# A change to a kernel

A Trainium2 kernel in raw Bass. Each change is traced through the code before it is run; then its result is given, and at the end why.

## The inputs

From the reference program:

~~~python
D_MODEL = 1024
BATCH = 1
SEQ = 256
DEPTH = 2
CTX_LEN = 256
GRID_W = 64
EPS = 1e-6
NA_HEADS = 8
NA_HEAD_DIM = 64
NA_WIDTH = NA_HEADS * NA_HEAD_DIM
NA_WIN_ROWS = 8
NA_WIN_COLS = 16
ROPE_THETA = 10000.0
ROT_HALF = NA_HEAD_DIM // 2
HG_HEADS = 4
HG_KEY_DIM = 128
HG_VAL_DIM = 128
HG_KEY_WIDTH = HG_HEADS * HG_KEY_DIM
HG_VAL_WIDTH = HG_HEADS * HG_VAL_DIM
HG_CHUNK = 64
GATE_FLOOR = 1e-30
IN_WIDTH = 3 * NA_WIDTH + 3 * HG_KEY_WIDTH + 2 * HG_VAL_WIDTH + 2 * D_MODEL
N_EXPERTS = 16
N_GROUPS = 4
EXPERTS_PER_GROUP = N_EXPERTS // N_GROUPS
TOP_K = 2
EXPERT_FF = 512
MASK_VALUE = -1e9
kernel_name = "hybrid_na_hgrn2_grouped_moe_dit"
_drawn_inputs = setup_inputs
def setup_inputs(seed: int = 0) -> dict:
    key = jax.random.key(seed)
    ks = jax.random.split(key, 24)
    D = D_MODEL
    def nrm(k, shape, scale):
        return jax.random.normal(k, shape, jnp.float32) * scale
    return {
        'x': nrm(ks[0], (BATCH, SEQ, D), 1.0),
        'c': nrm(ks[1], (BATCH, D), 1.0),
        'ctx': nrm(ks[2], (BATCH, CTX_LEN, D), 1.0),
        'c_ctx': nrm(ks[3], (D,), 1.0),
        'w_ada': nrm(ks[4], (DEPTH, D, 6 * D), 0.5 * D ** -0.5),
        'b_ada': nrm(ks[5], (DEPTH, 6 * D), 0.02),
        'norm1_g': 1.0 + nrm(ks[6], (DEPTH, D), 0.02),
        'w_in': nrm(ks[7], (DEPTH, D, IN_WIDTH), D ** -0.5),
        'na_rel_bias': nrm(ks[8], (DEPTH, NA_HEADS, 2 * NA_WIN_ROWS - 1, 2 * NA_WIN_COLS - 1), 0.1),
        'hg_lower_fwd': nrm(ks[9], (DEPTH, HG_KEY_WIDTH), 0.1),
        'hg_lower_bwd': nrm(ks[10], (DEPTH, HG_KEY_WIDTH), 0.1),
        'hg_norm_g': 1.0 + nrm(ks[11], (DEPTH, HG_VAL_DIM), 0.02),
        'w_na_o': nrm(ks[12], (DEPTH, NA_WIDTH, D), NA_WIDTH ** -0.5),
        'w_hg_o': nrm(ks[13], (DEPTH, HG_VAL_WIDTH, D), HG_VAL_WIDTH ** -0.5),
        'w_out': nrm(ks[14], (DEPTH, D, D), D ** -0.5),
        'norm2_g': 1.0 + nrm(ks[15], (DEPTH, D), 0.02),
        'w_router': nrm(ks[16], (D, N_EXPERTS), D ** -0.5),
        'router_bias': nrm(ks[17], (N_EXPERTS,), 0.01),
        'w_gate': nrm(ks[18], (DEPTH, N_EXPERTS, D, EXPERT_FF), D ** -0.5),
        'w_up': nrm(ks[19], (DEPTH, N_EXPERTS, D, EXPERT_FF), D ** -0.5),
        'w_down': nrm(ks[20], (DEPTH, N_EXPERTS, EXPERT_FF, D), EXPERT_FF ** -0.5),
        'final_g': 1.0 + nrm(ks[21], (D,), 0.02),
    }
def setup_inputs(seed=0):
    import zlib
    import numpy as np
    out = dict(_drawn_inputs(seed))
    spreads = {}
    factors = {'norm1_g': 3.862,
     'na_rel_bias': 6.673,
     'hg_lower_fwd': 5.843,
     'hg_lower_bwd': 8.0,
     'hg_norm_g': 4.19,
     'final_g': 7.61,
     'norm2_g': 3.032}
    for name, (base, spread) in spreads.items():
        noise = np.random.default_rng([zlib.crc32(name.encode()), seed]).standard_normal(out[name].shape)
        drawn = base * np.exp(spread * noise) if base else spread * noise
        out[name] = __import__('jax').numpy.asarray(drawn.astype(out[name].dtype))
    for name, factor in factors.items():
        out[name] = (out[name] * factor).astype(out[name].dtype)
    return out
~~~

## The kernel

This version passes the check below. Parts that the changes do not touch are left out, as marked.

~~~python
import itertools
import numpy as np
import concourse.bass as bass
from concourse import mybir
from contextlib import ExitStack
D = 1024
SEG = 256
TOK = 2 * SEG
DEPTH = 2
P = 128
KT = D // P
GRID_W = 64
# ... lines 13 to 21 left out
SLOTS = 4
SLOT = 4096
# ... lines 24 to 41 left out
def build(nc, A, out, stop=99):
# ... lines 43 to 46 left out
    def fixed(name, shape, dtype=f32, offset=None):
        size = int(np.prod(shape[1:])) * (1 if dtype == u8 else 4)
        where = at[0] if offset is None else offset
        if offset is None:
            at[0] += (size + 31) // 32 * 32
        return nc.alloc_sbuf_tensor_at(name, shape, dtype, offset=where)
    xT = fixed("xT", [P, KT, TOK])
    hT_at = at[0]
    hT = fixed("hT", [P, KT, TOK])
    ring_at = at[0]
    ring = fixed("ring", [P, SLOTS, SLOT])
    ring_lo = fixed("ring_lo", [P, SLOTS, SLOT], f32r, offset=ring_at)
    const = fixed("const", [P, C_N])
# ... lines 60 to 66 stand in the diff
    pick_expert = fixed("pick_expert", [P, N_EXPERTS])
    mod = fixed("mod", [P, DEPTH, 48, 2])
    gain1 = fixed("gain1", [P, DEPTH, KT, 2])
    gain2 = fixed("gain2", [P, DEPTH, KT, 2])
    lower = fixed("lower", [P, 2, DEPTH, HG_HEADS])
    upper = fixed("upper", [P, 2, DEPTH, HG_HEADS])
    lowtmp_at = at[0]
    lowtmp = fixed("lowtmp", [P, 8, 2, HG_HEADS])
    over_at = N_EXPERTS
    place = fixed("place", [P, 4, over_at + 3 * N_EXPERTS])
# ... lines 77 to 100 left out
    A0 = at[0]
    KB = 1024
# ... lines 103 to 113 left out
    pair = [fixed(f"pair{i}", [P, 2, 4, SEG], offset=(B0 + 24 * KB if i < 2 else ring_at + SPARE_LANE * SLOT * 4) + i % 2 * 8 * KB)
# ... lines 115 to 176 left out
    w_hi = [fixed("w_hi0", [P, SLOT], f32r, offset=hT_at), fixed("w_hi1", [P, SLOT], f32r, offset=A0 + 48 * KB)]
# ... lines 178 to 207 left out
    GATE, UP, DOWN = range(3)
    LANE = ((5, 1), (0, 3), (2, 4))
    LANES = SLOTS + 2
    slab_at = [ring_at + 16 * KB * i for i in range(SLOTS)] + [A0 + 92 * KB, A0 + 76 * KB]
    assert slab_at[4] + 16 * KB <= nc.sbuf_usable_end
    FIRST, AGAIN = (6, 7, 0, 1, 2, 3, 4, 5), tuple(range(LANES))
    LATE_ORDER = [(0, GATE), (0, UP)]
    for e in range(1, N_EXPERTS):
        LATE_ORDER += [(e, GATE), (e, UP), (e - 1, DOWN)]
    LATE_ORDER += [(N_EXPERTS - 1, DOWN)]
    narrow_at = slab_at[:SLOTS] + [B0, hT_at, A0 + 16 * KB, B0 + 16 * KB]
    narrow_slab = [fixed(f"narrow_slab{i}", [P, SLOT], offset=narrow_at[i]) for i in range(len(FIRST))]
# ... lines 220 to 225 stand in the diff
    feed_lo = [fixed(f"feed_lo{i}", [P, KT, DEALT], f32r, offset=A0 + 8 * KB * i + 4 * KB) for i in range(2)]
    feed_rows = [fixed(f"feed_rows{i}", [P, D], offset=A0 + 16 * KB + 4 * KB * i) for i in range(2)]
    y_out = [fixed(f"y_out{i}", [P, D], offset=A0 + 24 * KB + 4 * KB * i) for i in range(2)]
    hot = fixed("hot", [P, 2, 4, P], f32r, offset=A0 + 24 * KB)
    which = fixed("which", [P, 4, 2, N_EXPERTS], offset=A0 + 28 * KB)
    which_x = fixed("which_x", [P, 4, 2, N_EXPERTS], offset=A0 + 28 * KB + 512)
    which_tok = fixed("which_tok", [P, 4, 2, N_EXPERTS], f32r, offset=A0 + 29 * KB)
    numbered = fixed("numbered", [P, P], offset=A0 + 30 * KB)
    f_silu = fixed("f_silu", [P, FF], offset=A0 + 32 * KB)
# ... lines 235 to 246 left out
    names = """const_loaded vec_loaded x_loaded tables_loaded skew_stored bias_loaded out_stored psum_ready side_ready blanks_ready cond_ready
        pick2_ready ada_row ada_mod
        lower_ready square_ready square_added norm_std normed_ready h_ready q_ready
# ... lines 250 to 259 left out
        rows_there0 rows_there1 y_stored0 y_stored1 row_of_ready tok_there0 tok_there1 tok_there2 tok_there3
        tok_scaled tok_joined tok_turned tok_added rows_back back_hi back_lo
        chunk_high chunk_low row_over way_high way_low tile_high tile_low head_high head_low
        dve_chain""".split()
    with ExitStack() as ctx:
        sem = {n: ctx.enter_context(nc.semaphore(n)) for n in names}
        slot_full = [ctx.enter_context(nc.semaphore(f"slot_full{i}")) for i in range(len(FIRST))]
        bank = [ctx.enter_context(nc.psum_tensor(f"bank{i}", [P, 512], f32)) for i in range(8)]
        block = ctx.enter_context(nc.Block())
        loads, lane = [], []
# ... lines 270 to 275 stand in the diff
        for l in range(DEPTH):
            if l == 1:
                loads += ada_loads[16:20]
# ... lines 279 to 291 stand in the diff
                    loads += [("ahead", i) for i in range(SLOTS)]
                    lane += range(SLOTS)
                keys = [("moe", ph, e, k) for e, k in (LATE_ORDER if ph == 2 else [(e, k) for e in range(n) for k in range(3)])]
                loads += keys
                turn = (None, tuple(range(SLOTS)), FIRST, AGAIN)[ph]
                lane += [LANE[k][e % 2] if ph == 0 else turn[n % len(turn)] for n, (_, _, e, k) in enumerate(keys)]
        def slot(key):
            return ring[:, lane[slot_of(key)], :]
        def full(key):
            n = slot_of(key)
            return slot_full[lane[n]], 16 * lane[:n + 1].count(lane[n])
        def loads_before(ph):
            b = slot_of(("moe", ph, 0, 0))
            counts = [lane[:b].count(i) for i in range(len(FIRST))]
            assert len(set(counts[:SLOTS])) == 1
            return counts
        def last_in(n):
            return max(m for m in range(n) if lane[m] == lane[n])
        ready, reader, last_use, spent = {}, {}, {}, {}
        in_bank = [None] * 8
        counts = {}
        slot_spent = {}
# ... lines 314 to 319 left out
        def is_ready(key):
            return sem[ready[key][2]], ready[key][1]
        def result(key):
            return bank[ready[key][0]]
# ... lines 324 to 376 left out
        def expert_slab(e, kind):
            i = LANE[kind][e % 2]
            return slab[i], slab_lo[i], (slot_full[i], 16 * (loads_before(0)[i] + e // 2 + 1))
        def half_of(e, kind):
            return high[GATE if (e, kind) == (N_EXPERTS - 1, DOWN) else kind]
        PAIRED = 12
        def squares_before(count):
            return KT * count + (KT if count > 2 else 0)
        def sums_before(count):
            return (KT - 1) * count - (KT - 1 - PAIRED // 2 if count > 2 else 0)
        def stds_before(count):
            return count + (1 if count > 2 else 0)
        def after(engine, name, count):
            if count > 0:
                engine.wait_ge(sem[name], count)
        def swing(l, u):
# ... lines 393 to 403 stand in the diff
        pairs_before = (0, len(pairs_of(0)))
        def rows(hp, all_segs):
            return slice(4 * hp, 4 * hp + 4) if all_segs else slice(4 * hp + 1, 4 * hp + 4, 2)
        def slot_low(key):
            return ring_lo[:, lane[slot_of(key)], :]
        def chunk_of(x, k, at):
            return x.rearrange("p (k n) -> p k n", k=k)[:, :, at * P:(at + 1) * P]
        def near_chunk(l, n):
            key = ("in", l, 4 + n // 4)
            return key, chunk_of(slot(key), KT, n % 4), chunk_of(slot_low(key), KT, n % 4), near_hi[n % 2]
        def row_home(s, k):
            return query_row[k % 4] if s == 3 else values_row[k % 4] if s == 2 else hgate_row[k % 7] if s == 7 else row_hi[(0, 1, 2, 3, 4, 0, 1, 2)[k]]
        def near_row(l, s, k):
            key = ("in", l, s)
            whole, low = [x.rearrange("p (k n) -> p k n", k=KT)[:, k, :] for x in (slot(key), slot_low(key))]
# ... lines 419 to 438 left out
        def gate_chunk(l, n):
            br, d = n // KT, n % KT
            key = ("in", l, (8, 10)[br] + d // 4)
            return key, chunk_of(slot(key), KT, d % 4), chunk_of(slot_low(key), KT, d % 4), (gate_hi, late_gate_hi)[l][n % 2]
        def way_chunk(l, n):
            br, d = n // KT, n % KT
            key = (("nao", "hgo")[br], l)
            return key, chunk_of(slot(key), 4, d), chunk_of(slot_low(key), 4, d), (way_hi, late_way_hi)[l][n % 2]
        def out_chunk(l, d):
            key = ("out", l, d // 4)
            return key, chunk_of(slot(key), KT, d % 4), chunk_of(slot_low(key), KT, d % 4), (out_hi, late_gate_hi)[l][d % 2]
# ... lines 450 to 472 left out
        def _(pe):
            def open_bank(key, who, side=False, at=None):
                if at is not None:
                    b = at
                    jobs[0] += 1
                    ready[key] = (b, jobs[0], "psum_ready")
                elif side:
                    b = 6 + sides[0] % 2
                    sides[0] += 1
                    ready[key] = (b, sides[0], "side_ready")
                else:
# ... lines 484 to 486 left out
                    ready[key] = (b, jobs[0], "psum_ready")
                if in_bank[b] is not None:
                    pe.wait_ge(*read_by(in_bank[b]))
                in_bank[b] = key
                counts[who] = counts.get(who, 0) + 1
                reader[key] = (who, counts[who])
                return bank[b]
            pe.wait_ge(sem["const_loaded"], 16)
            pe.wait_ge(sem["cond_ready"], 1)
            def ada_rows(n, at=None):
# ... lines 497 to 503 stand in the diff
                    jobs[0] += 1
                    ready[key] = (ready[key][0], jobs[0], "psum_ready")
                o = bank[ready[key][0]]
                a = COND_AT - 2 * (n - first)
                for k in range(KT):
                    r = 32 * (k % 4)
                    mm = T.matmul(o[r:r + 32, :], cond[:, k, a:a + 32], w[:, k, :], start=(n == first and k < 4),
                                  stop=(n + 1 == end and k >= 4))
                mm.then_inc(sem["psum_ready"], 1)
                slot_spent[slot_of(ada_loads[n])] = (sem["psum_ready"], jobs[0])
            def ada_turn(n):
                g = ada_group(n)[0]
                o = open_bank(("adaT", g), "ada_mod")
                pe.wait_ge(*read_by(("ada", g)))
                if g == 0:
                    pe.wait_ge(sem["pick2_ready"], 2)
                for j in range(4):
                    mm = T.matmul(o[:, 8 * j:8 * j + 8], adarow[:, g % 2, j * P:(j + 1) * P], pick2[:],
                                  start=True, stop=True)
                mm.then_inc(sem["psum_ready"], 1)
# ... lines 524 to 536 left out
            def tokens_by_halves(l, s, who, hi, lo, there=None):
                outs = [open_bank(("in", l, s, t), who) for t in range(4)]
                for k in range(KT):
                    key, _, w_low, w_high = near_row(l, s, k)
                    pe.wait_ge(sem["way_high"], way_no(l, s, k))
                    for x, name in ((hi, "tile_high"), (lo, "tile_low")):
                        if there is not None:
                            pe.wait_ge(sem[name], there + k + 1)
# ... lines 545 to 552 left out
                slot_spent[slot_of(key)] = (sem["psum_ready"], jobs[0])
            def features_by_halves(l, s, who, hi, lo, there=None, first=0):
                outs = [open_bank(("in", l, s, c), who) for c in range(4)]
                for k in range(KT):
                    key, _, w_low, w_high = near_row(l, s, k)
                    pe.wait_ge(sem["way_high"], way_no(l, s, k))
                    for x, name in ((hi, "tile_high"), (lo, "tile_low")):
                        if there is not None:
                            pe.wait_ge(sem[name], there + k + 1)
# ... lines 562 to 570 left out
                slot_spent[slot_of(key)] = (sem["psum_ready"], jobs[0])
# ... lines 572 to 576 left out
            for l in range(DEPTH):
# ... lines 578 to 581 left out
                if l == 0:
                    mean_square(("ms", l, 0), 0, 0)
                    spread_rstd(0, 0)
                    for n in range(4):
                        ada_rows(n)
                    ada_turn(3)
                pe.wait_ge(*full(("in", l, 3)))
                if l == 0:
                    features_by_halves(0, 3, "q_ready", whole(early_hi), whole(early_lo), 0)
                w = slot(("in", l, 3)).rearrange("p (k n) -> p k n", k=KT)
                outs = [open_bank(("in", l, 3, c), "q_ready") for c in range(4)] if l else []
                for k in range(KT if l else 0):
                    pe.wait_ge(sem["h_ready"], KT * 2 * l + k + 1)
# ... lines 595 to 599 left out
                if l:
                    slot_spent[slot_of(("in", l, 3))] = (sem["psum_ready"], jobs[0])
                for n in range(8):
# ... lines 603 to 617 left out
                    if n % 4 == 3:
                        slot_spent[slot_of(key)] = (sem["psum_ready"], jobs[0])
# ... lines 620 to 624 left out
                def project_beside(first, end):
                    for m in range(first, end):
                        s, c, k = m // 32, m // 8 % 4, m % 8
                        w = slot(("in", l, s)).rearrange("p (k n) -> p k n", k=KT)
                        a = lo if s == 0 else 0
                        if m % 32 == 0:
                            pe.wait_ge(*full(("in", l, s)))
# ... lines 632 to 637 left out
                        if m % 32 == 31:
                            slot_spent[slot_of(("in", l, s))] = (sem["side_ready"], sides[0])
# ... lines 640 to 671 left out
                slot_spent[slot_of(("in", l, 5))] = (sem["psum_ready"], jobs[0])
# ... lines 673 to 687 left out
                if l == 0:
                    ada_rows(4)
                    ada_rows(5)
# ... lines 691 to 700 left out
                if l == 0:
                    ada_turn(5)
# ... lines 703 to 706 left out
                for p in range(per + 4):
# ... lines 708 to 739 left out
                    if m is not None:
                        ada_rows(m, 7)
                    m = beside_pair(l, p - 1)
                    if ends_group(m):
                        ada_turn(m)
# ... lines 745 to 752 left out
                def wide_gates():
                    for n in range(16):
# ... lines 755 to 766 left out
                        if d % 4 == 3:
                            slot_spent[slot_of(key)] = (sem["psum_ready"], jobs[0])
# ... lines 769 to 787 left out
                        if d == KT - 1:
                            slot_spent[slot_of(key)] = (sem["psum_ready"], jobs[0])
# ... lines 790 to 792 left out
                def wide_out():
                    chunks, tiles = chunks_before[l] + 8 + 16, tiles_before[l] + 2 * KT
                    for d in range(KT):
# ... lines 796 to 822 left out
                        if d % 4 == 3:
                            slot_spent[slot_of(key)] = (sem["psum_ready"], jobs[0])
# ... lines 825 to 854 left out
                for k in range(KT):
                    pe.wait_ge(sem["h_ready"], KT * (2 * l + 1) + k + 1)
# ... lines 857 to 859 left out
                for t in range(2 * (l > 0), 4):
                    for half in range(2):
                        o = open_bank(("rows", l, t, half), ("rows_kept", "hrow_ready")[l])
                        for j in range(4):
                            mm = T.transpose(o[:, j * P:(j + 1) * P], hT[:, 4 * half + j, t * P:(t + 1) * P], ident)
                        mm.then_inc(sem["psum_ready"], 1)
                    if t == 2 * (l > 0):
                        pe.wait_ge(*read_by(("route", l)))
                        o = open_bank(("scores", l), "scores_ready")
                        for x in range(2 * (l > 0), 4):
# ... lines 870 to 875 stand in the diff
                pe.wait_ge(sem["blanks_ready"], 3)
                T.matmul(o[:, first * N_EXPERTS:5 * N_EXPERTS], later, chosen_and_blank[:, first:5, :], start=True, stop=False)
                for t in range(first, 4):
                    mm = T.matmul(o[:, (t + 1) * N_EXPERTS:5 * N_EXPERTS], ones,
                                  chosen[:, t, :].unsqueeze(1).to_broadcast([P, 4 - t, N_EXPERTS]), start=False, stop=(t == 3))
# ... lines 881 to 886 stand in the diff
                    for n in range(8):
# ... lines 888 to 893 stand in the diff
                if l == 1:
                    pe.wait_ge(sem["hrow_ready"], 4)
                def dealt_experts():
                    def turn_rows(e):
                        pe.wait_ge(sem[f"rows_there{e % 2}"], 16 * (e // 2 + 1 + e % 2))
                        for half in range(2):
                            after(pe, "feed_low", 2 * (e - 1) + half + 1)
                            for j in range(4):
                                d = 4 * half + j
# ... lines 903 to 929 left out
                    def down(e):
                        w = half_of(e, DOWN)[:].rearrange("p (k n) -> p k n", k=4)
                        low = expert_slab(e, DOWN)[1][:].rearrange("p (k n) -> p k n", k=4)
# ... lines 933 to 953 left out
                    for e in range(N_EXPERTS):
# ... lines 955 to 957 left out
                        by_high(e, UP)
                        by_low(e, UP)
# ... lines 960 to 965 left out
                def join_tokens():
                    def add_squares(sg, ks):
                        for k in ks:
# ... lines 969 to 971 left out
                            if n < PAIRED:
                                if k % 2:
                                    continue
# ... lines 975 to 1113 left out
                def narrow_experts(ph):
                    filled = loads_before(ph)
                    def weights(i, e, g):
                        m = LATE_ORDER.index((e, g)) if ph == 2 else 3 * e + g
                        turn = FIRST if ph == 2 else AGAIN
                        at = turn[m % len(turn)]
                        full_at = 16 * (filled[at] + m // len(turn) + 1)
# ... lines 1121 to 1247 left out
                for ph in ((1,), (2, 3))[l]:
                    for m in range(3 * phases[ph][1]):
                        e, kind = LATE_ORDER[m] if ph == 2 else (m // 3, m % 3)
                        name, k = spent_by[l][kind]
                        slot_spent[slot_of(("moe", ph, 0, 0)) + m] = total(ph, None, name, e, k)
                if l == 0:
                    pe.wait_ge(sem["y_kept"], 2 * N_EXPERTS)
                    pe.wait_ge(*total(1, None, "x_added", phases[1][1] - 1, 4))
                    for n in range(16, 20):
                        ada_rows(n, 4)
                    join_tokens()
                    ada_turn(19)
                    continue
# ... lines 1261 to 1270 left out
        def _(sp):
# ... lines 1272 to 1274 left out
            def source(key):
                if key[0] == "ada":
                    return A["w_ada"][key[1], :, key[2] * 512:(key[2] + 1) * 512].rearrange("(k p) n -> p k n", p=P), KT
                if key[0] == "in":
                    return A["w_in"][key[1], :, key[2] * 512:(key[2] + 1) * 512].rearrange("(k p) n -> p k n", p=P), KT
                if key[0] == "out":
                    return A["w_out"][key[1], :, key[2] * 512:(key[2] + 1) * 512].rearrange("(k p) n -> p k n", p=P), KT
                return A["w_na_o" if key[0] == "nao" else "w_hg_o"][key[1]].rearrange("(k p) n -> p k n", p=P), 4
            def fill(n):
                src, k = source(loads[n])
                sp.dma_start(ring[:, lane[n], :].rearrange("p (k n) -> p k n", k=k), src)\
                    .then_inc(slot_full[lane[n]], 16)
            flat = [A[w].rearrange("l e (p k) n -> (l e) p k n", p=P) for w in ("w_gate", "w_up", "w_down")]
            def fill_first(m):
                at, (e, kind) = FIRST[m % len(FIRST)], LATE_ORDER[m]
                sp.dma_start(narrow_slab[at][:].rearrange("p (k n) -> p k n", k=(KT, KT, 4)[kind]), flat[kind][N_EXPERTS + e])\
                    .then_inc(slot_full[at], 16)
            for n in range(SLOTS):
                fill(n)
            sp.dma_start(levmask_f[:], A["levmask"]).then_inc(sem["tables_loaded"], 16)
            sp.dma_start(router[:, :, 0:N_EXPERTS], A["w_router"].rearrange("(k p) n -> p k n", p=P)).then_inc(sem["tables_loaded"], 16)
            n = SLOTS
            for l in range(DEPTH):
                base = slot_of(("moe", 2 * l, 0, 0))
# ... lines 1299 to 1305 stand in the diff
                        sp.wait_ge(*is_ready(("o", l, HG_HEADS - 1)))
                        sp.wait_ge(sem["skew_stored"], 16 * 4 * NA_HEADS * DEPTH)
                        sp.dma_start(bias_skew[:].rearrange("p h q c -> p (h q c)"), skew_table[l]).then_inc(sem["bias_loaded"], 16)
                    if loads[n] == ("in", 0, 0):
                        for layer, r, h in itertools.product(range(DEPTH), range(4), range(NA_HEADS)):
                            src = A["rel_bias_reversed"]
                            skew = bass.AP(src.tensor, ((layer * NA_HEADS + h) * 15 + 7 - r) * 31 + 15 + 1 - GRID_W,
                                           [[1, GRID_W], [31, 4], [1, GRID_W]])
                            at = (h * 2 + r // 2) * 4 * GRID_W
                            sp.dma_start(skew_table[layer, 64 * (r % 2):64 * (r % 2) + 64, at:at + 4 * GRID_W]
                                         .rearrange("p (a c) -> p a c", a=4), skew).then_inc(sem["skew_stored"], 16)
                    if loads[n] == ("in", 1, 11):
                        sp.wait_ge(sem["og_ready"], 8)
                        for m in range(2):
                            fill_first(m)
# ... lines 1321 to 1327 stand in the diff
                    src = flat[m % 3][expert] if isinstance(expert, int) else flat[m % 3][expert, :, :, :]
                    to = ring[:, s, :] if l == 0 else narrow_slab[s][:]
                    sp.dma_start(to.rearrange("p (k n) -> p k n", k=k), src).then_inc(slot_full[s], 16)
                def fill_spent(ph, i, e, m):
                    name, k = spent_by[l][(m - (SLOTS, LANES)[l]) % 3]
                    sp.wait_ge(*total(ph, i, name, e + (m - (SLOTS, LANES)[l]) // 3, k))
                def fill_slab(e, kind):
                    to, _, (there, _) = expert_slab(e, kind)
                    sp.dma_start(to[:].rearrange("p (k n) -> p k n", k=(KT, KT, 4)[kind]), flat[kind][e])\
                        .then_inc(there, 16)
                def store_y(e):
# ... lines 1339 to 1346 stand in the diff
                            sp.wait_ge(sem["merged_ready"], 16)
                        else:
                            sp.wait_ge(sem["h_ready"], 2 * KT)
                        fill_slab(e, kind)
                    def refill(e, kind, over, count):
                        if e + 2 < N_EXPERTS:
                            sp.wait_ge(sem[over], count)
                            fill_slab(e + 2, kind)
                        elif LANE[kind][e % 2] < SLOTS:
                            sp.wait_ge(sem[over], count)
                            fill(first_after[LANE[kind][e % 2]])
                    first_after = {i: slot_of(ada_loads[16 + i]) for i in range(SLOTS)}
                    for e in range(-1, N_EXPERTS):
                        if e >= 0:
                            refill(e, UP, "up_over", e + 1)
                        if e + 1 < N_EXPERTS:
                            refill(e + 1, GATE, "gate_over", e + 2)
                        if e >= 0:
                            refill(e, DOWN, "down_over", 2 * e + 2)
                            if e + 1 < N_EXPERTS:
                                store_y(e)
                else:
                    for m in range(2, 3 * N_EXPERTS):
# ... lines 1370 to 1374 left out
                        elif at < SLOTS:
                            sp.wait_ge(*slot_spent[last_in(base + m)])
# ... lines 1377 to 1383 left out
                with sp.If(crowded > dealt_first[l]):
# ... lines 1385 to 1395 left out
                    if l == 0:
                        for m in sorted(first_after.values()):
                            sp.wait_ge(*slot_spent[last_in(m)])
# ... lines 1399 to 1405 left out
                n = slot_of(("moe", 2 * l + 1, 0, 0)) + 3 * phases[2 * l + 1][1] + (SLOTS if l == 0 else 0)
            if stop <= 30:
                for i in range(LANES):
                    sp.wait_ge(slot_full[i], 16 * lane[:n].count(i))
                sp.wait_ge(sem["x_loaded"], 16)
                sp.wait_ge(sem["tables_loaded"], 32)
            if stop > 30:
                for b in range(4):
                    sp.wait_ge(sem[("h_ready", "normed_ready")[b % 2]], KT * 4 + b // 2 + 1)
# ... lines 1415 to 1418 left out
        def _(act):
# ... lines 1420 to 1426 left out
            def ada_keep(n):
                g = ada_group(n)[0]
                act.wait_ge(*is_ready(("ada", g)))
                if g >= 2:
                    act.wait_ge(*is_ready(("adaT", g - 2)))
                S.activation(adarow[:, g % 2, :], result(("ada", g))[:, :], ACT.Copy).then_inc(sem["ada_row"], 1)
# ... lines 1433 to 1455 left out
            def modulate(count, lo, gain, shift, behind=None):
                for k in range(KT):
# ... lines 1458 to 1462 left out
                    op.then_inc(sem["h_ready"], 1)
# ... lines 1464 to 1472 left out
            for l in range(DEPTH):
# ... lines 1474 to 1477 left out
                if l == 0:
                    norm(("ms", 0, 0), 0, 0, None)
                    ada_keep(3)
                def near_high(n):
# ... lines 1482 to 1484 left out
                    if n % 4 == 0:
                        act.wait_ge(*full(key))
# ... lines 1487 to 1489 left out
                def row_high(s, k):
                    key, w, _, high = near_row(l, s, k)
                    if k == 0:
                        act.wait_ge(*full(key))
# ... lines 1494 to 1502 left out
                def tile_high(k):
                    act.wait_ge(sem["h_ready"], KT * 2 * l + k + 1)
# ... lines 1505 to 1582 left out
                while extra:
# ... lines 1584 to 1599 left out
                if l == 0:
                    ada_keep(5)
# ... lines 1602 to 1618 left out
                def gate_high(n):
# ... lines 1620 to 1622 left out
                    if n % 4 == 0:
                        act.wait_ge(*full(key))
# ... lines 1625 to 1627 left out
                def way_high(n):
# ... lines 1629 to 1631 left out
                    if n % KT == 0:
                        act.wait_ge(*full(key))
# ... lines 1634 to 1636 left out
                def out_high(d):
# ... lines 1638 to 1640 left out
                    if d % 4 == 0:
                        act.wait_ge(*full(key))
# ... lines 1643 to 1683 left out
                for p in range(per + 2):
# ... lines 1685 to 1708 left out
                    if ends_group(m):
                        ada_keep(m)
# ... lines 1711 to 1750 left out
                def dealt_experts():
                    def split_high(e, kind):
                        w, _, there = expert_slab(e, kind)
                        act.wait_ge(*there)
                        if half_of(e, kind) is high[kind]:
                            after(act, ("gate_over", "up_over", "down_over")[kind], e * (2 if kind == DOWN else 1))
# ... lines 1757 to 1765 left out
                                         bank[2 + half][:, 0:4 * DEALT], ACT.Copy).then_inc(sem["feed_high"], 1)
                    def make_silu(e):
                        act.wait_ge(sem["gate_over"], e + 1)
                        after(act, "act_made", e)
                        S.activation(f_silu[0:DEALT, :], bank[0][0:DEALT, :], ACT.Silu).then_inc(sem["silu_made"], 1)
                    def keep_y(e):
                        if e >= 2:
                            act.wait_ge(sem[f"y_stored{e % 2}"], 16 * (e // 2))
                        for half in range(2):
# ... lines 1775 to 1782 stand in the diff
                    for e in range(N_EXPERTS):
                        if e + 1 < N_EXPERTS:
                            keep_feed(e + 1)
                        if e + 1 < N_EXPERTS:
                            split_high(e, DOWN)
                            split_high(e + 1, UP)
                        act.wait_ge(sem["turned_act"], e + 1)
                        after(act, "down_over", 2 * e)
                        S.activation(f_acts_hi[:].rearrange("p k c -> p (k c)"), bank[5][:, 0:4 * DEALT], ACT.Copy)\
# ... lines 1792 to 1796 left out
                        elif e + 1 < N_EXPERTS:
                            split_high(e + 1, DOWN)
# ... lines 1799 to 1802 left out
                def join_tokens():
                    ada_keep(19)
# ... lines 1805 to 1930 left out
            if stop > 30:
# ... lines 1932 to 1942 left out
                for b in (0, 2):
# ... lines 1944 to 1948 left out
                    op.then_inc(sem["h_ready"], 1)
        @block.gpsimd
        def _(pool):
            for l in range(DEPTH):
# ... lines 1953 to 1990 left out
                if l:
                    continue
# ... lines 1993 to 2018 left out
        def _(dve):
# ... lines 2020 to 2047 left out
            def ada_mod(n):
                g, first, end = ada_group(n)
                size = end - first
                dve.wait_ge(*is_ready(("adaT", g)))
                b = vec[:, VEC_BADA + 4 * first:VEC_BADA + 4 * end]\
                    .rearrange("p (i j) -> p i j", j=4).unsqueeze(3).to_broadcast([P, size, 4, 2])
                got = result(("adaT", g))[:, 0:32].rearrange("p (j i c) -> p i j c", j=4, c=2)[:, 0:size]
                to = mod[:].rearrange("p l m c -> p (l m) c")[:, 4 * first:4 * end, :]
                V.tensor_tensor(to.rearrange("p (i j) c -> p i j c", j=4), got, b, ALU.add).then_inc(sem["ada_mod"], 1)
                for l, at in ((0, 3), (0, 9), (1, 3), (1, 9)):
                    if first <= 12 * l + at < end:
                        gain, at_scale, at_g = ((gain1, KT, VEC_N1), (gain2, 4 * KT, VEC_N2))[at // 9]
                        dve.wait_ge(sem["ada_mod"], g + 1)
                        w = vec[:, at_g + KT * l:at_g + KT * (l + 1)].unsqueeze(2).to_broadcast([P, KT, 2])
                        link(V.scalar_tensor_tensor(gain[:, l], mod[:, l, at_scale:at_scale + KT, :], 1.0, w,
                                                    ALU.add, ALU.mult))
# ... lines 2064 to 2074 left out
            def norm(count, lo, behind=None):
                dve.wait_ge(*is_ready(("rstd", count)))
                rstd = result(("rstd", count))
                for k in range(KT):
                    if k >= 2:
                        dve.wait_ge(sem["h_ready"], KT * count + k - 1)
# ... lines 2081 to 2092 left out
            for n in (3,):
# ... lines 2094 to 2096 left out
                ada_mod(n)
# ... lines 2098 to 2103 left out
            for l in range(DEPTH):
# ... lines 2105 to 2124 left out
                if l == 1:
                    ada_mod(19)
# ... lines 2127 to 2218 left out
                def collect(hp, unit, u):
                    lev = unit - 1
                    for h in range(2):
                        if lev > LEVELS:
# ... lines 2223 to 2225 left out
                            continue
# ... lines 2227 to 2317 left out
                for p in range(per + 5):
                    if l == 0 and p == 1:
                        ada_mod(5)
# ... lines 2321 to 2328 left out
                    if ends_group(m):
                        ada_mod(m)
# ... lines 2331 to 2373 left out
                def wide_gates():
# ... lines 2375 to 2381 left out
                    for n in range(16):
                        merge(n)
                        gate_low(n + 2)
                        if n > KT:
                            merged_low(n - 1 - KT)
                        way_low(n + 2)
                        if 1 <= n <= HG_HEADS:
                            scale_head(n - 1)
                        if n == 6:
                            for h in range(4):
                                dve.wait_ge(sem["head_high"], 8 * l + 4 + h + 1)
                                low_half(oh_lo[:, h, lo:], oh[:, h, lo:], oh_high(l, h), "head_low")
                        if n >= 14:
# ... lines 2395 to 2401 stand in the diff
                    op.then_inc(sem["pick2_ready"], 1)
                for d in range(KT):
                    dve.wait_ge(*is_ready(("out", l, d)))
                    add_scaled(result(("out", l, d)), l, d, 2 * KT, lo).then_inc(sem["x_updated"], 1)
                    if d:
                        add_square(2 * l + 1, d - 1, lo)
                    out_low(d + 2)
                add_square(2 * l + 1, KT - 1, lo)
                if stop <= 10 * l + 5:
# ... lines 2411 to 2438 left out
                pl = place[:, t0:4, 0:N_EXPERTS]
                def route_to_slots():
# ... lines 2441 to 2458 left out
                    dve.wait_ge(*is_ready(("place", l)))
                    before = result(("place", l))[:, 0:4 * N_EXPERTS].rearrange("p (t e) -> p t e", e=N_EXPERTS)
# ... lines 2461 to 2466 left out
                    V.tensor_reduce(crowd[:], result(("place", l))[:, 4 * N_EXPERTS:5 * N_EXPERTS], AX.X, ALU.max)
# ... lines 2468 to 2487 left out
                def route_by_expert():
# ... lines 2489 to 2504 left out
                    dve.wait_ge(*is_ready(("place", l)))
                    link(V.scalar_tensor_tensor(pl, result(("place", l))[:, t0 * N_EXPERTS:4 * N_EXPERTS]
# ... lines 2507 to 2510 left out
                    link(V.tensor_reduce(crowd[:], result(("place", l))[:, 4 * N_EXPERTS:5 * N_EXPERTS], AX.X, ALU.max))
# ... lines 2512 to 2517 left out
                def dealt_experts():
                    def split_low(e, kind):
                        w, low, _ = expert_slab(e, kind)
                        dve.wait_ge(sem[("gate_high", "up_high", "down_high")[kind]], e + 1)
                        V.tensor_tensor(low[:], w[:], half_of(e, kind)[:].bitcast(f32), ALU.subtract)\
                         .then_inc(sem[("gate_low", "up_low", "down_low")[kind]], 1)
                    def keep_feed(e):
                        for half in range(2):
                            a = slice(4 * half, 4 * half + 4)
                            dve.wait_ge(sem["feed_high"], 2 * e + half + 1)
                            V.tensor_tensor(feed_lo[e % 2][:, a, :].rearrange("p k c -> p (k c)"), bank[2 + half][:, 0:4 * DEALT],
# ... lines 2529 to 2536 stand in the diff
                        if e + 1 < N_EXPERTS:
                            keep_feed(e + 1)
                        dve.wait_ge(sem["silu_made"], e + 1)
                        dve.wait_ge(sem["up_over"], e + 1)
                        after(dve, "turned_act", e)
                        V.tensor_tensor(dealt(f_acts[0:DEALT, :], 4), in_turn(bank[1][0:DEALT, :], 4), in_turn(f_silu[0:DEALT, :], 4), ALU.mult).then_inc(sem["act_made"], 1)
                        if e + 1 < N_EXPERTS:
                            split_low(e, DOWN)
                        dve.wait_ge(sem["act_high"], e + 1)
# ... lines 2546 to 2548 left out
                        if e + 1 < N_EXPERTS:
                            split_low(e + 1, UP)
                        if e + 2 < N_EXPERTS:
                            split_low(e + 2, GATE)
                        elif e + 1 < N_EXPERTS:
                            split_low(e + 1, DOWN)
# ... lines 2555 to 2637 left out
                def narrow_experts(ph):
                    def pick_group(i, e, own):
                        dve.wait_ge(*total(ph, i, "cols_gathered", e - 1, 1))
                        for n in range(1 if own else 4):
# ... lines 2642 to 2646 left out
                            op = V.tensor_tensor(to, (numbers.unsqueeze(1) if own else numbers).to_broadcast(wide),
                                                 place[:, t0:4, at_e].unsqueeze(3 if own else 2).to_broadcast(wide),
# ... lines 2649 to 2707 left out
                with dve.If(crowded > dealt_first[l]):
                    count = phases[2 * l + 1][1]
                    first, at_place, at_weight = phases[2 * l + 1][0], (place_over, place)[l], (weight_over, weight)[l]
# ... lines 2711 to 2808 left out
~~~

## The check

Each version is built for the chip and then run in the instruction-level simulator with its race detector on. The run must end, and the outputs must be finite and agree with the reference within bounds. A version can fail by a data race, a semaphore race, a deadlock, NaN or inf, wrong values, a read of memory that it has not written, or a refusal by the build. The simulator fills memory that was never written with NaN and refuses most reads of bytes that still belong to an earlier tile.

## Change 1, to the kernel above

~~~diff
--- before.py
+++ after.py
@@ -60,7 +60,7 @@
     levmask = fixed("levmask", [P, LEVELS, P], u8)
     vec = fixed("vec", [P, VEC_N])
     router = fixed("router", [P, KT, 32])
-    ADA_GROUPS = ((0, 4), (4, 6), (6, 10), (10, 14), (14, 16), (16, 20), (20, 24))
+    ADA_GROUPS = ((0, 4), (4, 6), (6, 10), (14, 16), (10, 14), (16, 20), (20, 24))
     COND_AT = 6
     cond = fixed("cond", [P, KT, COND_AT + 32])
     pick2 = fixed("pick2", [P, 8])
@@ -220,6 +220,7 @@
     slab = [fixed(f"slab{i}", [P, SLOT], offset=slab_at[i]) for i in range(LANES)]
     slab_lo = [fixed(f"slab_lo{i}", [P, SLOT], f32r, offset=slab_at[i]) for i in range(LANES)]
     high = [fixed(f"high{i}", [P, SLOT], f32r, offset=(A0 + 44 * KB, A0 + 60 * KB, hT_at)[i]) for i in range(3)]
+    gap_slab = [fixed(f"gap_slab{i}", [P, SLOT], offset=A0 + (44 + 16 * i) * KB) for i in range(2)]
     square_late = fixed("square_late", [P, 2 * KT, SEG], offset=A0)
     hrow = fixed("hrow", [P, 4, D], offset=A0)
     feed_hi = [fixed(f"feed_hi{i}", [P, KT, DEALT], f32r, offset=A0 + 8 * KB * i) for i in range(2)]
@@ -270,6 +271,7 @@
         order = (2, 0, 3, 1)
         def slot_of(key):
             return loads.index(key)
+        GAP_LANES = (6, 7, 6, 7)
         ada_loads = [("ada", l, s) for l in range(DEPTH) for s in range(12)]
         loads += ada_loads[0:4]
         lane += order
@@ -279,13 +281,16 @@
                 lane += range(SLOTS)
             loads += [("in", l, s) for s in (3, 4, 5, 6, 0, 1, 2, 7)]
             turn = [0, 1, 2, 3, 0, 1, 3, 0]
-            loads += ada_loads[4:16] if l == 0 else ada_loads[20:24]
-            turn += [1, 2, 3, 1, 2, 0, 3, 1, 2, 0, 3, 1] if l == 0 else [1, 2, 3, 1]
+            loads += ada_loads[4:10] + ada_loads[14:16] if l == 0 else ada_loads[20:24]
+            turn += [1, 2, 3, 1, 2, 0, 3, 1] if l == 0 else [1, 2, 3, 1]
             loads += [("in", l, 8), ("nao", l), ("in", l, 9), ("hgo", l), ("in", l, 10), ("in", l, 11)]
             turn += [2, 3, 0, 1, 2, 3]
             loads += [("out", l, 0), ("out", l, 1)]
             turn += [0, 2]
             lane += [order[x] for x in turn]
+            if l == 0:
+                loads += ada_loads[10:14]
+                lane += GAP_LANES
             assert len(set(lane.count(i) for i in range(SLOTS))) == 1, [lane.count(i) for i in range(4)]
             for ph, n in ((2 * l, N_EXPERTS), (2 * l + 1, (OVER_ROUNDS, 3)[l] * N_EXPERTS)):
                 if ph == 1:
@@ -393,11 +398,14 @@
             return (4, 5) if l == 0 else (4 + u % 2,)
         def ada_group(n):
             return next((g, a, b) for g, (a, b) in enumerate(ADA_GROUPS) if a <= n < b)
+        def ada_place(n):
+            gap = {10: slab[LANE[UP][1]], 11: gap_slab[0], 12: gap_slab[1], 13: slab[LANE[DOWN][1]]}
+            return gap[n][:] if n in gap else slot(ada_loads[n])
         def ends_group(n):
             return n is not None and n + 1 == ada_group(n)[2]
         def beside_pair(l, p):
             if l == 0:
-                return 6 + p if 0 <= p < 10 else None
+                return {0: 6, 2: 7, 4: 8, 6: 9, 8: 14, 10: 15}.get(p)
             return 19 + p if 1 <= p <= 4 else None
         def pairs_of(l):
             return [(j, q) for j in range(NA_HEADS // 2) for sg in segs_of[l] for q in (2 * sg, 2 * sg + 1)]
@@ -497,7 +505,7 @@
                 g, first, end = ada_group(n)
                 key = ("ada", g)
                 pe.wait_ge(*full(ada_loads[n]))
-                w = slot(ada_loads[n]).rearrange("p (k n) -> p k n", k=KT)
+                w = ada_place(n).rearrange("p (k n) -> p k n", k=KT)
                 if n == first:
                     open_bank(key, "ada_row", at=at)
                 else:
@@ -870,6 +878,8 @@
                             mm = T.matmul(o[:, x * N_EXPERTS:(x + 1) * N_EXPERTS], scores_t[l][:, x * P:(x + 1) * P],
                                           pick_expert[:], start=True, stop=True)
                         mm.then_inc(sem["psum_ready"], 1)
+                if l == 0:
+                    ada_rows(10)
                 o = open_bank(("place", l), "place_ready")
                 pe.wait_ge(sem["chosen_ready"], l + 1)
                 first = 2 * (l > 0)
@@ -881,6 +891,8 @@
                 mm.then_inc(sem["psum_ready"], 1)
                 if l == 1:
                     x_as_rows(0)
+                else:
+                    ada_rows(11)
                 if l == 0:
                     o = open_bank(("slots", l), "slots_kept")
                     pe.wait_ge(sem["slots_hot"], 1)
@@ -888,6 +900,9 @@
                         mm = T.matmul(o[:, 0:N_EXPERTS], hot[:, n % 2, n // 2, :], which_tok[:, n // 2, n % 2, :],
                                       start=(n == 0), stop=(n == 7))
                     mm.then_inc(sem["psum_ready"], 1)
+                    ada_rows(12)
+                    ada_rows(13)
+                    ada_turn(13)
                 for b in range(main_banks[0]):
                     pe.wait_ge(*read_by(in_bank[b]))
                 tiles = list(range(2 * (l > 0), 4))
@@ -1299,7 +1314,8 @@
                 if l == 1:
                     for t in range(4):
                         sp.wait_ge(sem[f"tok_there{t}"], 32)
-                while n < base:
+                gap_loads = slot_of(ada_loads[10]) if l == 0 else base
+                while n < gap_loads:
                     if last_in(n) not in slot_spent:
                         break
                     if loads[n] == ada_loads[(6, 22)[l]]:
@@ -1321,7 +1337,7 @@
                     sp.wait_ge(*slot_spent[last_in(n)])
                     fill(n)
                     n += 1
-                if n < base or ("place", l) not in ready:
+                if n < gap_loads or ("place", l) not in ready:
                     break
                 def fill_expert(m, expert):
                     s, k = m % (SLOTS, LANES)[l], (KT, KT, 4)[m % 3]
@@ -1339,8 +1355,28 @@
                     sp.wait_ge(sem["y_kept"], 2 * e + 2)
                     sp.dma_start(expert_table[e * DEALT:(e + 1) * DEALT, :], y_out[e % 2][0:DEALT, :]).then_inc(sem[f"y_stored{e % 2}"], 16)
                 if l == 0:
+                    def fill_gap(n):
+                        there, count = full(ada_loads[n])
+                        if n >= 12:
+                            sp.wait_ge(there, count - 16)
+                        sp.dma_start(ada_place(n).rearrange("p (k n) -> p k n", k=KT), source(ada_loads[n])[0]).then_inc(there, 16)
                     for e, kind in ((0, GATE), (0, UP), (1, GATE), (0, DOWN), (1, UP), (1, DOWN)):
                         i = LANE[kind][e]
+                        if (e, kind) == (1, UP):
+                            sp.wait_ge(*slot_spent[max(m for m in range(base) if lane[m] == i)])
+                            fill_gap(10)
+                            sp.wait_ge(*is_ready(("out", 0, KT - 1)))
+                            fill_gap(11)
+                            fill_gap(12)
+                            sp.wait_ge(sem["h_ready"], 2 * KT)
+                            fill_gap(13)
+                            sp.wait_ge(*slot_spent[slot_of(ada_loads[10])])
+                            fill_slab(e, kind)
+                            continue
+                        if (e, kind) == (1, DOWN):
+                            sp.wait_ge(*slot_spent[slot_of(ada_loads[13])])
+                            fill_slab(e, kind)
+                            continue
                         if i < SLOTS:
                             sp.wait_ge(*slot_spent[max(m for m in range(base) if lane[m] == i)])
                         elif i == LANE[GATE][0]:
@@ -1775,8 +1811,11 @@
                             act.wait_ge(sem["down_over"], 2 * e + half + 1)
                             S.activation(y_out[e % 2][0:DEALT, half * 512:(half + 1) * 512], bank[6 + half][0:DEALT, :], ACT.Copy)\
                                 .then_inc(sem["y_kept"], 1)
+                    act.wait_ge(*slot_spent[slot_of(ada_loads[11])])
                     split_high(0, GATE)
+                    act.wait_ge(*slot_spent[slot_of(ada_loads[12])])
                     split_high(0, UP)
+                    ada_keep(13)
                     keep_feed(0)
                     make_silu(0)
                     split_high(1, GATE)
@@ -2395,7 +2434,7 @@
                             out_low(n - 14)
                     merged_low(KT - 1)
                 wide_gates()
-                dve.wait_ge(sem["ada_mod"], ada_group(12 * l + 11)[0] + 1)
+                dve.wait_ge(sem["ada_mod"], ada_group(12 * l + (9, 11)[l])[0] + 1)
                 for d in range(KT * l):
                     op = V.tensor_scalar(gain_diag[:, d, :], ident, mod[:, l, 5 * KT + d, 0:1], None, ALU.mult)
                 if l:
@@ -2529,8 +2568,10 @@
                                             feed_hi[e % 2][:, a, :].rearrange("p k c -> p (k c)").bitcast(f32),
                                             ALU.subtract).then_inc(sem["feed_low"], 1)
                     split_low(0, GATE)
+                    ada_mod(13)
                     keep_feed(0)
                     split_low(0, UP)
+                    dve.wait_ge(sem["ada_mod"], ada_group(13)[0] + 1)
                     rows_and_shares()
                     split_low(1, GATE)
                     for e in range(N_EXPERTS):
~~~

### Trace

1. The diff in order.
 - `ADA_GROUPS`: (14,16) becomes group 3, (10,14) group 4.
 - `gap_slab`: two 16 KB names at A0+44 and A0+60 KB.
 - `loads`/`lane`: layer 0 takes ada 10..13 out of the ring turn and appends them on lanes 6,7,6,7.
 - `ada_place`, `beside_pair`, and the `ada_rows` operand.
 - PE: `ada_rows(10..13)` and `ada_turn(13)` around `place` and `slots`.
 - SP: loop bound `gap_loads`, `fill_gap`, new waits before (1,UP) and (1,DOWN).
 - ACT: two waits and `ada_keep(13)`.
 - DVE: the early `ada_mod` wait is lowered in layer 0; `ada_mod(13)` and a wait are added in `dealt_experts`.

2. Lane balance. The first four ada loads give one per lane. The turns are [0,1,2,3,0,1,3,0], [1,2,3,1,2,0,3,1], [2,3,0,1,2,3], [0,2]. Turn 0: 3+1+1+1=6. Turn 1: 2+3+1=6. Turn 2: 1+2+2+1=6. Turn 3: 2+2+2=6. With the first fill each lane has 7, so the assert holds, and the asserted range does not include lanes 6 and 7. `loads_before(0)` for lanes 4 and 5 is still 0.

3. Can semaphores 6 and 7 be met by the wrong fill? Load 10 brings `slot_full[6]` to 16 and load 11 brings `slot_full[7]` to 16. `fill_gap(12)` does `sp.wait_ge(there, count - 16)`, that is 32-16=16, before issuing; 13 does the same on lane 7. Two DMAs therefore never share one semaphore in flight, the hazard the Trainium skill's DMA page describes. In layer 1, `loads_before(2)` counts 2 on both lanes, so the first narrow wait is 16*(2+0+1)=48, matching `fill_first`. Agreement.

4. Group order. ACT's `ada_keep` and DVE's `ada_mod` come as 3, 5, 9, 15, 13, 19, 23, giving groups 0,1,2,3,4,5,6. The counts in `ada_row` and `ada_mod` follow the opening order on PE: 14 opens at p=8, 10 opens after the scores. `ada_keep` for g=4 writes `adarow[:,0]` after waiting for `adaT` 2; g=5 writes index 1 after `adaT` 3. Within the group, `a = COND_AT - 2*(n-first)` is 6,4,2,0. No slip.

5. Trips of the pair loop. Layer 0 has 4*2*2=16 pairs, so PE runs p=0..19. The map issues 6,7,8,9 at p=0,2,4,6, turns group 2 at p=7, issues 14 at p=8 and 15 at p=10, and turns at p=11. The ACT range is 18 and the DVE range 21, so the ends fit the printed ranges. Bank 7 is held from p=0 to 6; it was already held over several trips with the same `at=7`. Reopening at p=8 waits for `read_by(("ada",2))`. The ring loads behind: 14 needs 6 spent, 15 needs 7 spent, in-8 needs 8 spent, nao needs 14 spent. All are earlier PE work.

6. Does anything read `mod` before the delayed group? Each ada load covers four m columns: 10 and 11 are layer 0's 5*KT gate, 12 and 13 are layer 1's shift. The lowered DVE wait is `ada_group(9)[0]+1=3`, covering 3*KT and 4*KT (ada 6..9), which `gain2` and the second norm use. `gain_diag` is built only for `KT * l`, hence not in layer 0. `gain1` of layer 1 needs at=15, in group 3, with scale columns from 14 and 15. The expert gate is applied after `dealt_experts`, behind the new `dve.wait_ge(sem["ada_mod"], 5)`. Layer 1's ACT shift read comes after DVE work behind that wait. Any hidden wait on the old group number is not visible.

7. PSUM. `ada_rows(10)` opens a rotating bank; only `place` and `slots` open before `ada_rows(13)`. Whether rotation counts openings or jobs, those are offsets 1 and at most 3. Reuse of the partial sum would need a very short rotation. The start flag falls only on n=10, k<4, one per 32-row quadrant, as the PSUM page's zero region requires. The rotation lines are left out.

8. Deadlock test. Is there a cycle PE → ACT → PE? PE's `ada_turn(13)` waits for `ada_keep(13)`. ACT reaches it after ada 11 and 12 are spent and slabs (0,GATE) and (0,UP) are full. SP issued those two before (1,UP), behind `merged_ready` and a spent ring slot. PE has issued 11..13 by then. DVE's `ada_mod(13)` sits after `split_low(0, GATE)`, which needs only `gate_high`, and before `keep_feed(0)`. PE's loop over `read_by(in_bank[b])` therefore gets `ada_mod`=5 before it must turn rows. `slots_kept` already had to precede DVE's `keep_feed(0)`, so it does not depend on the later `rows_and_shares`. No cycle.

9. SP cycle test. At (1,UP) SP issues 10, then waits for `out` ready, issues 11 and 12, waits `h_ready` 16, issues 13, then waits for 10 spent. PE reads 10 after scores, whose `h_ready` work does not need SP. 13 is issued before any wait on PE's expert stage. (1,DOWN) waits for 13 spent, and PE reaches that after `slots`. Closes.

10. Bytes. Load 10 goes to slab 3 after the lane's last ring use is spent; (1,UP) overwrites it after 10 is spent. Load 13 goes to slab 4 (A0+92 KB) behind the same `h_ready` 2*KT that guarded (1,DOWN). Loads 11 and 12 cover A0+44..76 KB, the bytes of `high[0]` and `high[1]`; ACT's `split_high(0, ...)` is preceded by waits on `slot_spent` of 11 and 12. Slab 5 begins at A0+76 and does not overlap.

11. The other tenants of A0+44..76 include `w_hi[1]` at A0+48..64. Is `is_ready(("out", 0, KT - 1))` enough? It means PE finished the last output chunk, so its weight and activation halves are consumed, and the ACT and DVE halves feeding those matmuls precede them. Squares or norm scratch at these offsets would be exposed, but their addresses are left out; the printed `square_late` is at A0. Nothing printed shows an overlap.

12. Operands: f32 tiles of 4096 elements viewed as KT x 512, as the ring slots were; DMA destinations are SBUF with 128 partitions. No rule is touched.

13. Forecast: the riskiest new access is the DMA of 11 and 12 into A0+44..76 KB, closed by the `out` wait before and the two `slot_spent` waits on ACT after. What stays open is hidden scratch there and hidden `ada_mod` waits. The printed lines point to a pass.

Verdict before the run: it passes the check (chance of passing: 77 in 100).

### Result

The version passed the check. It also gave the right result on a Trainium2 chip.

## Why change 1 passed

A near version deadlocked:

~~~text
DeadlockException: Deadlock detected!
simulate(): machine quiescent with 38 timeline(s) still parked — deadlock:
  core 0 I-10940: parked on SemWait { wait: SyncWait { sync_type: semaphore, id: 147, ant_name: Some("x_updated"), wait_mode: sem_ge_imm, wait_value: Some(1), wait_reg: None }, receive_overhead_ns: 8 }
  core 0 I-12750: parked on SemWait { wait: SyncWait { sync_type: semaphore, id: 201, ant_name: Some("tokens_stored"), wait_mode: sem_ge_imm, wait_value: Some(64), wait_reg: None }, receive_overhead_ns: 8 }
[cut]
~~~

From that version to this one:

~~~diff
--- before.py
+++ after.py
@@ -2435,5 +2435,5 @@
                     merged_low(KT - 1)
                 wide_gates()
-                dve.wait_ge(sem["ada_mod"], ada_group(12 * l + 11)[0] + 1)
+                dve.wait_ge(sem["ada_mod"], ada_group(12 * l + (9, 11)[l])[0] + 1)
                 for d in range(KT * l):
                     op = V.tensor_scalar(gain_diag[:, d, :], ident, mod[:, l, 5 * KT + d, 0:1], None, ALU.mult)
@@ -2572,4 +2572,5 @@
                     keep_feed(0)
                     split_low(0, UP)
+                    dve.wait_ge(sem["ada_mod"], ada_group(13)[0] + 1)
                     rows_and_shares()
                     split_low(1, GATE)
~~~

The place most easily broken is the wait that DVE makes after `wide_gates()` in layer 0. Regrouping puts ada 10 to 13 in group 4. In the near version, `ada_group(12 * l + 11)[0] + 1` therefore asks for `ada_mod` 5. The fifth increment comes from `ada_mod(13)` in `dealt_experts`, later in the same DVE program and after the layer-0 `add_scaled` calls that raise `x_updated`. DVE would wait for its own later instruction. PE's `ada_rows(10)` also comes after the scores, which are made from the updated x.

The message fits. A timeline is parked on `x_updated` with `wait_value: Some(1)`, so not even the first increment came. The `tokens_stored` wait is likely downstream, and the DVE wait itself is not among the printed timelines.

The passing line asks for `ada_group(9)[0] + 1` = 3, which the turns of 3, 5 and 9 supply. That covers ada 6 to 9, while `gain_diag` has `KT * l` = 0 trips in layer 0. The added `dve.wait_ge(sem["ada_mod"], ada_group(13)[0] + 1)` stands after `ada_mod(13)`, so it can be met, and it keeps the group-4 values ordered before `rows_and_shares()`. The lowered wait without that second wait was not run.

The deciding rule comes from the code: an in-order queue cannot pass a wait whose increment lies behind it.

The trace in hindsight. The forecast was right. Step 6 came closest: it computed the lowered wait as 3 and showed that no layer-0 reader before the experts needs group 4. It treated the line as a data question only. Steps 8 and 9 tested cycles through PE, ACT, SP and the DVE work in `dealt_experts`, but never asked whether 5, the value that the unlowered line gives under the new grouping, could be reached after `wide_gates()`; the near run shows that it could not.

Steps 7 and 11 rested on left-out bank rotation and scratch addresses; step 6's later readers of `mod` and step 5's `per` are likewise unprinted. The result settles the doubts about hidden `ada_mod` waits and scratch under loads 11 and 12 for the simulator, and the correct chip run agrees.

To carry over. When a change moves a producer later and renumbers its group, recompute every wait derived from the group index, and, where the waiting engine itself makes the increments that the wait asks for, check that they come before it on that engine's own queue.
